# A change to a kernel

A Trainium2 kernel in Tile for eight cores. Each change is traced through the code before it is run; then its result is given, and at the end why.

## The inputs

From the reference program:

~~~python
D_MODEL = 1024
BATCH = 1
SEQ = 512
DEPTH = 2
HEAD_DIM = 64
ROT_DIM = HEAD_DIM // 4
ROPE_THETA = 500000.0
DIFF_HEADS = 4
DIFF_VDIM = 2 * HEAD_DIM
DIFF_QK_WIDTH = DIFF_HEADS * 2 * HEAD_DIM
DIFF_V_WIDTH = DIFF_HEADS * DIFF_VDIM
DIL_HEADS = 8
DIL_WIDTH = DIL_HEADS * HEAD_DIM
DIL_PATTERNS = ((128, 1), (512, 4), (2048, 16))
RNN_WIDTH = D_MODEL
LRU_BLOCKS = 16
LRU_BLOCK = RNN_WIDTH // LRU_BLOCKS
LRU_C = 8.0
CONV_WIDTH = 4
N_BRANCHES = 3
Q_BLOCK = 128
MEM_TOKENS = 256
XATTN_HEADS = 4
XATTN_HEAD_DIM = D_MODEL // XATTN_HEADS
FFN_HIDDEN = -(-8 * D_MODEL // (3 * 256)) * 256
DEEPNORM_ALPHA = (2 * DEPTH) ** 0.25
DEEPNORM_BETA = (8 * DEPTH) ** -0.25
LN_EPS = 1e-5
IN_SPLITS = (DIFF_QK_WIDTH, DIFF_QK_WIDTH, DIFF_V_WIDTH, RNN_WIDTH, RNN_WIDTH,
             DIL_WIDTH, DIL_WIDTH, DIL_WIDTH, N_BRANCHES * D_MODEL)
IN_WIDTH = sum(IN_SPLITS)
kernel_name = "hybrid_diffattn_rglru_dilated_deepnorm"
_drawn_inputs = setup_float32
def setup_float32(seed: int = 0) -> dict:
    key = jax.random.key(0)
    ks = iter(jax.random.split(key, 32))
    nrm = lambda shape, scale: jax.random.normal(next(ks), shape, jnp.float32) * scale
    L, D = DEPTH, D_MODEL
    u = jax.random.uniform(next(ks), (L, RNN_WIDTH), jnp.float32, minval=0.9, maxval=0.999)
    p = u ** (1.0 / LRU_C)
    lru_lambda = jnp.log(p) - jnp.log1p(-p)
    return {
        "x": nrm((BATCH, SEQ, D), 1.0),
        "mem": nrm((BATCH, MEM_TOKENS, D), 1.0),
        "w_in": nrm((L, D, IN_WIDTH), D ** -0.5),
        "lam_qk": nrm((L, 4, HEAD_DIM), 0.1),
        "diff_subln": 1.0 + nrm((L, DIFF_VDIM), 0.05),
        "conv_w": nrm((L, CONV_WIDTH, RNN_WIDTH), CONV_WIDTH ** -0.5),
        "conv_b": nrm((L, RNN_WIDTH), 0.01),
        "gate_w": nrm((L, 2, LRU_BLOCKS, LRU_BLOCK, LRU_BLOCK), LRU_BLOCK ** -0.5),
        "gate_b": nrm((L, 2, RNN_WIDTH), 0.01),
        "lru_lambda": lru_lambda,
        "w_br_a": nrm((L, DIFF_V_WIDTH, D), DIFF_V_WIDTH ** -0.5),
        "w_br_b": nrm((L, RNN_WIDTH, D), RNN_WIDTH ** -0.5),
        "w_br_c": nrm((L, DIL_WIDTH, D), DIL_WIDTH ** -0.5),
        "w_out": nrm((L, D, D), D ** -0.5 * DEEPNORM_BETA),
        "ln1_g": 1.0 + nrm((L, D), 0.02),
        "ln1_b": nrm((L, D), 0.02),
        "xq": nrm((L, D, D), D ** -0.5),
        "xkv": nrm((L, D, 2 * D), D ** -0.5),
        "xo": nrm((L, D, D), D ** -0.5 * DEEPNORM_BETA),
        "ln2_g": 1.0 + nrm((L, D), 0.02),
        "ln2_b": nrm((L, D), 0.02),
        "w_up": nrm((L, D, 2 * FFN_HIDDEN), D ** -0.5),
        "w_down": nrm((L, FFN_HIDDEN, D), FFN_HIDDEN ** -0.5 * DEEPNORM_BETA),
        "ln3_g": 1.0 + nrm((L, D), 0.02),
        "ln3_b": nrm((L, D), 0.02),
    }
def setup_float32(seed=0):
    import zlib
    import numpy as np
    out = dict(_drawn_inputs(seed))
    spreads = {}
    factors = {'diff_subln': 5.267, 'conv_b': 6.954, 'gate_b': 64.0}
    for name, (base, spread) in spreads.items():
        noise = np.random.default_rng([zlib.crc32(name.encode()), seed]).standard_normal(out[name].shape)
        drawn = base * np.exp(spread * noise) if base else spread * noise
        out[name] = __import__('jax').numpy.asarray(drawn.astype(out[name].dtype))
    for name, factor in factors.items():
        out[name] = (out[name] * factor).astype(out[name].dtype)
    return out
def setup_inputs():
    return {k: jnp.asarray(v).astype(jnp.bfloat16) for k, v in setup_float32(0).items()}
~~~

## The kernel

This version passes the check below. Lines that stand in the diff are not repeated here, as marked.

~~~python
import math
import numpy as np
import ml_dtypes
import concourse.bass as bass
from concourse import mybir
from concourse.kernels.custom_comms.mesh import tile_mesh_alltoall_device, tile_mesh_allgather_device
BF = mybir.dt.bfloat16
F32 = mybir.dt.float32
AF = mybir.ActivationFunctionType
ALU = mybir.AluOpType
AX = mybir.AxisListType
L = 2
ALPHA = (2 * L) ** 0.25
EPS = 1e-5
GROUPS = [list(range(8))]
NEG = -1.0e30
def input_shard_spec():
    return {}
def _tables():
    half = 8
    inv = 500000.0 ** (-2.0 * np.arange(half) / 16.0)
    ang = np.arange(512)[None, :] * inv[:, None]
    c = np.ones((64, 512))
    s = np.zeros((64, 512))
    c[0:8] = np.cos(ang)
    c[8:16] = np.cos(ang)
    s[0:8] = np.sin(ang)
    s[8:16] = np.sin(ang)
    c = np.concatenate([c, c], 0)
    s = np.concatenate([s, s], 0)
    perm = np.zeros((128, 128))
    for o in (0, 64):
        for d in range(8):
            perm[o + d + 8, o + d] = -1.0
            perm[o + d, o + d + 8] = 1.0
    ident = np.eye(128)
    q = np.arange(512)[:, None]
    k = np.arange(512)[None, :]
    d = q - k
    causal = d >= 0
    cnt = (causal & (d <= 128)).astype(int) + (causal & (d % 4 == 0)) + (causal & (d % 16 == 0))
    lc = np.where(cnt > 0, np.log(np.maximum(cnt, 1)), 0.0)
    hi = lc.astype(ml_dtypes.bfloat16).astype(np.float64)
    lo = np.where(cnt > 0, lc - hi, 0.0)
    hi = np.where(cnt > 0, hi, NEG)
    his, los = [], []
    for b in range(4):
        his.append(hi[b * 128:(b + 1) * 128, :(b + 1) * 128])
        los.append(lo[b * 128:(b + 1) * 128, :(b + 1) * 128])
    tri = np.where(causal[:128, :128], 0.0, NEG)
    big = np.concatenate([ident, perm, tri] + his + los, 1)
    return np.concatenate([c, s], 1).astype(np.float32), big.astype(ml_dtypes.bfloat16)
def kernel(tc, ins, outs):
    nc = tc.nc
    out = outs[0]
    cs_np, big_np = _tables()
    NB = big_np.shape[1]
    cs_d = nc.inline_tensor(cs_np, name="ropetab")
    big_d = nc.inline_tensor(big_np, name="bigtab")
    pid = nc.sync.partition_id()
    PE, DVE, ACT, GP = nc.tensor, nc.vector, nc.scalar, nc.gpsimd
    from contextlib import ExitStack
    es = ExitStack()
    with es:
        cp = es.enter_context(tc.sbuf_pool(name="const", bufs=1))
# ... lines 66 to 128 stand in the diff
        DVE.tensor_copy(vc[:], vps[:])
        def lnvec(j, l):
            g = ap2.tile([128, 8, 64], BF, name="lg", tag="lg")
            b = ap2.tile([128, 8, 64], BF, name="lb", tag="lb")
            GP.tensor_copy(g[:], vc[:, 32 * j + 8 * l:32 * j + 8 * l + 8].unsqueeze(2).to_broadcast([128, 8, 64]))
            GP.tensor_copy(b[:], vc[:, 32 * j + 16 + 8 * l:32 * j + 24 + 8 * l].unsqueeze(2).to_broadcast([128, 8, 64]))
            return g, b
        convd = cp.tile([128, L, 4, 128], BF, name="convd")
        for l in range(L):
            for t in range(4):
                GP.tensor_scalar(out=convd[:, l, t, :], in0=ident, scalar1=vc[:, 96 + 4 * l + t:97 + 4 * l + t], scalar2=1.0, op0=ALU.mult, op1=ALU.mult)
        hb = cp.tile([128, 4], F32, name="hb")
        DVE.tensor_scalar_mul(hb[:], vc[:, 104:108], 0.5)
        kap = cp.tile([128, 2], F32, name="kap")
        ACT.activation(kap[:], vc[:, 110:112], AF.Softplus, scale=-1.0)
        DVE.tensor_scalar_mul(kap[:], kap[:], -4.0)
        linit = [0.8 - 0.6 * math.exp(-0.3 * l) for l in range(L)]
        sg = cp.tile([128, L], F32, name="sg")
        for l in range(L):
            DVE.tensor_scalar_mul(sg[:, l:l + 1], vc[:, 112 + l:113 + l], 1.0 - linit[l])
        lamp = ap_.tile([128, L, 2, 64], F32, name="lamp", tag="t2")
        for l in range(L):
            DVE.tensor_mul(lamp[:, l], lam_t[:, l, 0::2, :], lam_t[:, l, 1::2, :])
        lams = cp.tile([128, L, 2], F32, name="lams")
        DVE.reduce_sum(lams[:], lamp[:], axis=AX.X)
        ACT.activation(lams[:], lams[:], AF.Exp)
        nlam = cp.tile([128, L], F32, name="nlam")
        for l in range(L):
            DVE.scalar_tensor_tensor(out=nlam[:, l:l + 1], in0=lams[:, l, 1:2], scalar=-linit[l], in1=lams[:, l, 0:1], op0=ALU.add, op1=ALU.subtract)
        ones = cp.tile([128, 128], BF, name="ones")
        DVE.memset(ones[:], 1.0 / 1024.0)
        ones2 = cp.tile([128, 128], BF, name="ones2")
# ... lines 161 to 187 stand in the diff
            wk, wq = x1[:, 0], x1[:, 1]
# ... lines 189 to 198 stand in the diff
                for k in range(8):
                    PE.transpose(p[:, k, :], wq[:, k, e * 128:(e + 1) * 128], ident)
                DVE.tensor_copy(wqT[:, e, :], p[:].rearrange("p a b -> p (a b)"))
            KT = ap_.tile([128, 2, 128], BF, name="KT", tag="KT")
            VT = ap_.tile([128, 2, 128], BF, name="VT", tag="VT")
            for (w, dst, sc) in ((wk, KT, 1.0 / 16.0), (wv, VT, 1.0)):
                p = ps([128, 2, 128])
                for e in range(2):
                    for k in range(8):
                        PE.matmul(p[:, e, :], lhsT=w[:, k, e * 128:(e + 1) * 128], rhs=memT[:, k, :], start=k == 0, stop=k == 7)
                ACT.activation(dst[:], p[:], AF.Copy, scale=sc)
            As = ap_.tile([128, 8, 128], BF, name="As", tag="As")
            for hf in range(2):
                p = ps([128, 4, 128])
                for i in range(4):
                    dtile = hf * 4 + i
                    for e in range(2):
                        PE.matmul(p[:, i, :], lhsT=wqT[:, e, dtile * 128:(dtile + 1) * 128], rhs=KT[:, e, :], start=e == 0, stop=e == 1)
                DVE.tensor_copy(As[:, hf * 4:hf * 4 + 4, :], p[:])
            Bs = ap_.tile([128, 1024], BF, name="Bs", tag="Bs")
            for n in range(2):
                p = ps()
                for e in range(2):
                    PE.matmul(p[:], lhsT=VT[:, e, :], rhs=wo[:, e, n * 512:(n + 1) * 512], start=e == 0, stop=e == 1)
# ... lines 223 to 241 stand in the diff
            s = ins["w_up"][l].rearrange("(k p) c -> p k c", p=128)
            nc.sync.dma_start(out=wu[:, :, 0:352], in_=s[:, :, bass.ds(pid * 352, 352)])
            nc.sync.dma_start(out=wu[:, :, 352:704], in_=s[:, :, bass.ds(pid * 352 + 2816, 352)])
# ... lines 245 to 259 stand in the diff
            DVE.tensor_copy(mean[:], st[:, 0:64])
            nm2 = ap_.tile([128, 64], F32, name="nm2", tag="nm2")
            DVE.scalar_tensor_tensor(out=nm2[:], in0=mean[:], scalar=-1.0, in1=mean[:], op0=ALU.mult, op1=ALU.mult)
# ... lines 263 to 287 stand in the diff
                p = proj(128 * i)
                r16 = ap2.tile([128, 512], BF, name="r16", tag="r16")
                ACT.activation(r16[:], p[:], AF.Copy, scale=0.125 if i == 0 else 1.0)
                pq = ps()
                PE.matmul(pq[:], lhsT=perm, rhs=r16[:], start=True, stop=True)
                a1 = ap_.tile([128, 512], F32, name="a1", tag="y")
                a2 = ap_.tile([128, 512], F32, name="a2", tag="t1")
                t = ap_.tile([128, 512], BF, name=f"qk{i}", tag=f"qk{i}")
                GP.tensor_tensor(out=a1[:], in0=r16[:], in1=cs[:, 0, :], op=ALU.mult)
                DVE.tensor_tensor(out=a2[:], in0=pq[:], in1=cs[:, 1, :], op=ALU.mult)
# ... lines 298 to 303 stand in the diff
                for k in range(8):
                    for rr in range(2):
                        PE.matmul(p[64 * rr:64 * rr + 64, :], lhsT=xT[:, 2 * t + rr, k, :], rhs=w[:, k, 256:448], start=k == 0, stop=k == 7)
                ACT.copy(V[:, t, 0:192], p[:])
                GP.tensor_copy(V[:, t, 192:256], V[:, t, 128:192])
            s1 = ap_.tile([128, 8, 4, 64], BF, name="s1", tag="A4")
            s2 = ap_.tile([128, 8, 2, 64], BF, name="s2", tag="s2")
            rxp = proj(448)
            xr = ap_.tile([128, 515], BF, name="xr", tag="xr")
            DVE.memset(xr[:, 0:3], 0.0)
            ACT.copy(xr[:, 3:515], rxp[:])
            xcp = ps()
            for t in range(4):
                PE.matmul(xcp[:], lhsT=convd[:, l, t, :], rhs=xr[:, t:t + 512], start=t == 0, stop=t == 3)
            xc = ap_.tile([128, 512], F32, name="xc", tag="xc")
            DVE.tensor_scalar(out=xc[:], in0=xcp[:], scalar1=vc[:, 108 + l:109 + l], scalar2=None, op0=ALU.add)
            xc16 = ap_.tile([128, 512], BF, name="xc16", tag="xc16")
            GP.tensor_copy(xc16[:], xc[:])
            tg = []
            for g in range(2):
                p = ps()
                PE.matmul(p[:], lhsT=bd[:, l, g, :], rhs=xc16[:], start=True, stop=True)
                t = ap_.tile([128, 512], F32, name=f"tg{g}", tag=f"tg{g}")
                ACT.activation(t[:], p[:], AF.Tanh, scale=0.5, bias=hb[:, 2 * l + g:2 * l + g + 1])
                tg.append(t)
            kp = kap[:, l:l + 1]
            a = ap_.tile([128, 512], F32, name="a", tag="a")
            ACT.activation(a[:], tg[0][:], AF.Exp, scale=kp, bias=kp)
            th = ap_.tile([128, 512], F32, name="th", tag="th")
            ACT.activation(th[:], tg[0][:], AF.Tanh, scale=kp, bias=kp)
# ... lines 334 to 354 stand in the diff
                    else:
                        PE.matmul(sp[:], lhsT=ident, rhs=big[:, hioff[b]:hioff[b] + n], start=False, stop=False)
# ... lines 357 to 387 stand in the diff
                    PE.matmul(pB[:, m, :], lhsT=wb[:, k, m * 128:(m + 1) * 128], rhs=r1[:, k, 3, :], start=k == 0, stop=k == 7)
            mB = ap_.tile([128, 8, 64], F32, name="mB", tag="tg1")
            DVE.tensor_tensor(out=mB[:], in0=pB[:], in1=r1[:, :, 1, :], op=ALU.mult)
# ... lines 391 to 397 stand in the diff
            oa = ap_.tile([128, 4, 64], F32, name="oa", tag="z")
# ... lines 399 to 415 stand in the diff
            mA = ap_.tile([128, 8, 64], F32, name="mA", tag="xc")
# ... lines 417 to 423 stand in the diff
            return layer_norm(hp, x16, 0, l)
# ... lines 425 to 434 stand in the diff
            rsum = ap2.tile([128, 2], F32, name="xrs", tag="xrs")
            for h in range(2):
                ACT.activation(P[:, h, :], sp[:, h, :], AF.Exp, bias=nm[:, h:h + 1], accum_out=rsum[:, h:h + 1])
# ... lines 438 to 450 stand in the diff
            return layer_norm(hp, x16, 1, l)
        def gather_x(x16):
            xT = ap_.tile([128, 8, 8, 64], BF, name="xT", tag="xT")
            tile_mesh_allgather_device(tc, xT[:].rearrange("p r k t -> p r (k t)"), x16[:].rearrange("p k t -> p (k t)"), "R p f -> S p R f", replica_groups=GROUPS)
            return xT
        def ffn(l, x16):
            xT = gather_x(x16)
            wu, wd = ffw[l]
            act = ap_.tile([128, 3, 512], BF, name="act", tag="act")
# ... lines 460 to 481 stand in the diff
                    (DVE.tensor_copy if i % 2 == 0 else ACT.copy)(snd[:, :, i, :], p[:].rearrange("p (s t) -> p s t", s=8))
                tile_mesh_alltoall_device(tc, rcv.rearrange("p r a b -> p r (a b)"), snd[:].rearrange("p r a b -> p r (a b)"), replica_groups=GROUPS)
# ... lines 484 to 505 stand in the diff
        xo = ap_.tile([64, 1024], BF, name="xo", tag="Bs")
        DVE.tensor_copy(xo[:], p[:])
        xg = wp.tile([64, 8, 1024], BF, name="xg", tag="Aa")
        tile_mesh_allgather_device(tc, xg[:], xo[:], "R p f -> S p R f", replica_groups=GROUPS)
        nc.sync.dma_start(out=out[0].rearrange("(r t) d -> t r d", t=64), in_=xg[:])
~~~

## The check

Each version is built for the chip and then run in the instruction-level simulator with its race detector on. The run must end, and the outputs must be finite and agree with the reference within bounds. A version can fail by a data race, a semaphore race, a deadlock, NaN or inf, wrong values, a read of memory that it has not written, or a refusal by the build. The simulator fills memory that was never written with NaN and refuses most reads of bytes that still belong to an earlier tile. Tile gives a tile its slot at its first write; tiles of one tag take their slots in the order in which the code first writes them, while other ready work may be reordered; a deadlock over slots is found when the kernel is built.

## Change 1, to the kernel above

~~~diff
--- before.py
+++ after.py
@@ -66,63 +66,80 @@
         wp = es.enter_context(tc.sbuf_pool(name="wts", bufs=1))
         ap_ = es.enter_context(tc.sbuf_pool(name="act", bufs=1))
         ap2 = es.enter_context(tc.sbuf_pool(name="act2", bufs=2))
-        pp = es.enter_context(tc.psum_pool(name="ps", bufs=8))
-        def ps(shape=(128, 512), dt=F32):
-            return pp.tile(list(shape), dt, name="ps", tag="ps")
-        xin = wp.tile([128, 4, 1024], BF, name="xin", tag="Aa")
-        win = [None] * L
-        def load_win(l):
-            w = wp.tile([128, 8, 1088], BF, name="win", tag="win")
-            src = ins["w_in"][l].rearrange("(k p) c -> p k c", p=128)
-            def ld(o, off, n):
-                nc.sync.dma_start(out=w[:, :, o:o + n], in_=src[:, :, off])
-            ld(0, bass.ds(pid * 64, 64), 64)
-            ld(64, bass.ds(pid * 64 + 3584, 64), 64)
-            ld(128, bass.ds(pid * 64 + 512, 64), 64)
-            ld(192, bass.ds(pid * 64 + 4096, 64), 64)
-            ld(256, bass.ds((pid // 2) * 128 + 1024, 128), 128)
-            ld(384, bass.ds(pid * 64 + 4608, 64), 64)
-            ld(448, bass.ds(pid * 128 + 1536, 128), 128)
-            ld(576, bass.ds(pid * 128 + 2560, 128), 128)
-            for i in range(3):
-                ld(704 + i * 128, bass.ds(pid * 128 + 5120 + 1024 * i, 128), 128)
-            win[l] = w
+        pp = es.enter_context(tc.psum_pool(name="ps", bufs=1))
+        PB = {"M": 3, "S": 3, "T": 1, "O": 1}
+        def ps(shape=(128, 512), dt=F32, tag="M"):
+            return pp.tile(list(shape), dt, name="ps" + tag, tag="ps" + tag, bufs=PB[tag])
+        def after(dma, inst):
+            tc.add_manual_dep(dma.ins, inst.ins.name, mybir.DependencyInfo(mybir.DependencyClass.Sync, mybir.DependencyReason.DATA), reason="dma order")
+        apid = nc.scalar.partition_id()
         big = cp.tile([128, NB], BF, name="big")
-        nc.gpsimd.dma_start(out=big[:], in_=big_d[:, :])
+        nc.sync.dma_start(out=big[:, 0:384], in_=big_d[:, 0:384])
         ident = big[:, 0:128]
         perm = big[:, 128:256]
         tri = big[:, 256:384]
         hioff = [384, 512, 768, 1152]
         looff = [384 + 1280, 512 + 1280, 768 + 1280, 1152 + 1280]
+        xin = wp.tile([128, 4, 1024], BF, name="xin", tag="Aa")
         for t in range(4):
             nc.sync.dma_start(out=xin[:, t, :], in_=ins["x"][0, t * 128:(t + 1) * 128, :])
-        load_win(0)
+        win = [None] * L
+        def win_pieces(l):
+            w = wp.tile([128, 8, 1088], BF, name="win", tag="win")
+            win[l] = w
+            src = ins["w_in"][l].rearrange("(k p) c -> p k c", p=128)
+            def ld(o, off, n):
+                return nc.sync.dma_start(out=w[:, :, o:o + n], in_=src[:, :, off])
+            return [
+                lambda: ld(0, bass.ds(pid * 64, 64), 64),
+                lambda: ld(64, bass.ds(pid * 64 + 3584, 64), 64),
+                lambda: ld(128, bass.ds(pid * 64 + 512, 64), 64),
+                lambda: ld(192, bass.ds(pid * 64 + 4096, 64), 64),
+                lambda: ld(256, bass.ds((pid // 2) * 128 + 1024, 128), 128),
+                lambda: ld(384, bass.ds(pid * 64 + 4608, 64), 64),
+                lambda: ld(448, bass.ds(pid * 128 + 1536, 128), 128),
+                lambda: ld(576, bass.ds(pid * 128 + 2560, 128), 128),
+                lambda: ld(704, bass.ds(pid * 128 + 5120, 128), 128),
+                lambda: ld(832, bass.ds(pid * 128 + 6144, 128), 128),
+                lambda: ld(960, bass.ds(pid * 128 + 7168, 128), 128)]
+        wpc = win_pieces(0)
+        for f in wpc[0:4]:
+            f()
         cs = cp.tile([128, 2, 512], F32, name="cs")
-        nc.gpsimd.dma_start(out=cs[:].rearrange("p a b -> p (a b)"), in_=cs_d[:, :])
-        xown = ap_.tile([64, 1024], BF, name="xown", tag="Bs")
-        nc.sync.dma_start(out=xown[:], in_=ins["x"][0, bass.ds(pid * 64, 64), :])
+        nc.sync.dma_start(out=cs[:].rearrange("p a b -> p (a b)"), in_=cs_d[:, :])
+        nc.sync.dma_start(out=big[:, 384:NB], in_=big_d[:, 384:NB])
+        for f in wpc[4:]:
+            f()
+        xT = ap_.tile([128, 8, 8, 64], BF, name="xT", tag="xT")
+        for t in range(4):
+            p = ps([128, 8, 2, 64], BF)
+            for k in range(8):
+                PE.transpose(p[:, k].rearrange("p a b -> p (a b)"), xin[:, t, k * 128:(k + 1) * 128], ident)
+            for rr in range(2):
+                (DVE.tensor_copy if rr == 0 else ACT.copy)(xT[:, 2 * t + rr], p[:, :, rr, :])
+        x16 = ap2.tile([128, 8, 64], BF, name="x16", tag="x16")
         vec = cp.tile([128, 128], BF, name="vec")
         DVE.memset(vec[:], 0.0)
         lnn = ["ln1_g", "ln1_b", "ln2_g", "ln2_b", "ln3_g", "ln3_b"]
         for i, n in enumerate(lnn):
-            nc.sync.dma_start(out=vec[16 * i:16 * i + 16, :], in_=ins[n][:, :].rearrange("l (k p) -> (l k) p", p=128))
-        sl = bass.ds(pid * 128, 128)
-        for l in range(L):
-            nc.sync.dma_start(out=vec[96 + 4 * l:100 + 4 * l, :], in_=ins["conv_w"][l, :, sl])
-            nc.sync.dma_start(out=vec[104 + 2 * l:106 + 2 * l, :], in_=ins["gate_b"][l, :, sl])
-        nc.sync.dma_start(out=vec[108:110, :], in_=ins["conv_b"][:, sl])
-        nc.sync.dma_start(out=vec[110:112, :], in_=ins["lru_lambda"][:, sl])
-        nc.sync.dma_start(out=vec[112:114, :], in_=ins["diff_subln"][:, :])
+            nc.scalar.dma_start(out=vec[16 * i:16 * i + 16, :], in_=ins[n][:, :].rearrange("l (k p) -> (l k) p", p=128))
+        sl = bass.ds(apid * 128, 128)
+        for l in range(L):
+            nc.scalar.dma_start(out=vec[96 + 4 * l:100 + 4 * l, :], in_=ins["conv_w"][l, :, sl])
+            nc.scalar.dma_start(out=vec[104 + 2 * l:106 + 2 * l, :], in_=ins["gate_b"][l, :, sl])
+        nc.scalar.dma_start(out=vec[108:110, :], in_=ins["conv_b"][:, sl])
+        nc.scalar.dma_start(out=vec[110:112, :], in_=ins["lru_lambda"][:, sl])
+        nc.scalar.dma_start(out=vec[112:114, :], in_=ins["diff_subln"][:, :])
         lam_t = ap_.tile([128, L, 4, 64], BF, name="lam_t", tag="t3")
         for l in range(L):
-            nc.sync.dma_start(out=lam_t[:, l], in_=ins["lam_qk"][l:l + 1].to_broadcast([128, 4, 64]) if False else ins["lam_qk"][l].flatten().partition_broadcast(128).rearrange("p (a b) -> p a b", a=4))
+            nc.scalar.dma_start(out=lam_t[:, l], in_=ins["lam_qk"][l:l + 1].to_broadcast([128, 4, 64]) if False else ins["lam_qk"][l].flatten().partition_broadcast(128).rearrange("p (a b) -> p a b", a=4))
         bd = cp.tile([128, L, 2, 128], BF, name="bd")
         DVE.memset(bd[:], 0.0)
         for i in range(2):
             for l in range(L):
-                nc.sync.dma_start(
+                nc.scalar.dma_start(
                     out=bd[64 * i:64 * i + 64, l, :, 64 * i:64 * i + 64],
-                    in_=ins["gate_w"][l, :, bass.ds(pid * 2 + i, 1), :, :].rearrange("g n c d -> c (g n) d"))
+                    in_=ins["gate_w"][l, :, bass.ds(apid * 2 + i, 1), :, :].rearrange("g n c d -> c (g n) d"))
         vps = ps([128, 128], BF)
         PE.transpose(vps[:], vec[:], ident)
         vc = cp.tile([128, 128], F32, name="vc")
@@ -161,27 +178,24 @@
         DVE.memset(ones2[:], 1.0 / 128.0)
         epsc = cp.tile([128, 1], F32, name="epsc")
         DVE.memset(epsc[:], EPS)
-        xT = ap_.tile([128, 8, 8, 64], BF, name="xT", tag="xT")
-        for t in range(4):
-            p = ps([128, 8, 2, 64], BF)
+        def own_x():
+            xown = ap_.tile([64, 1024], BF, name="xown", tag="Bs")
+            nc.sync.dma_start(out=xown[:], in_=ins["x"][0, bass.ds(pid * 64, 64), :])
+            p = ps([128, 8, 64], BF)
             for k in range(8):
-                PE.transpose(p[:, k].rearrange("p a b -> p (a b)"), xin[:, t, k * 128:(k + 1) * 128], ident)
-            for rr in range(2):
-                (DVE.tensor_copy if rr == 0 else ACT.copy)(xT[:, 2 * t + rr], p[:, :, rr, :])
-        p = ps([128, 8, 64], BF)
-        for k in range(8):
-            PE.transpose(p[:, k, :], xown[:, k * 128:(k + 1) * 128], ident[0:64, 0:64])
-        x16 = ap2.tile([128, 8, 64], BF, name="x16", tag="x16")
-        DVE.tensor_copy(x16[:], p[:])
+                PE.transpose(p[:, k, :], xown[:, k * 128:(k + 1) * 128], ident[0:64, 0:64])
+            DVE.tensor_copy(x16[:], p[:])
         memT = cp.tile([128, 8, 128], BF, name="memT")
-        memr = ap_.tile([128, 1024], BF, name="memr", tag="As")
-        nc.sync.dma_start(out=memr[:], in_=ins["mem"][0, bass.ds((pid % 2) * 128, 128), :])
-        p = ps([128, 8, 128], BF)
-        for k in range(8):
-            PE.transpose(p[:, k, :], memr[:, k * 128:(k + 1) * 128], ident)
-        DVE.tensor_copy(memT[:], p[:])
+        def prep_mem():
+            memr = ap_.tile([128, 1024], BF, name="memr", tag="As")
+            nc.sync.dma_start(out=memr[:], in_=ins["mem"][0, bass.ds((pid % 2) * 128, 128), :])
+            p = ps([128, 8, 128], BF)
+            for k in range(8):
+                PE.transpose(p[:, k, :], memr[:, k * 128:(k + 1) * 128], ident)
+            DVE.tensor_copy(memT[:], p[:])
         AB = [None] * L
-        def xprep(l):
+        xw = {}
+        def load_xw(l, gate=None):
             hd = (pid // 2) * 256
             x1 = wp.tile([128, 2, 8, 256], BF, name="x1", tag="wu")
             x2 = wp.tile([128, 4096], BF, name="x2", tag="wd")
@@ -189,10 +203,15 @@
             wv = x2[:, 0:2048].rearrange("p (k c) -> p k c", k=8)
             wo = x2[:, 2048:4096].rearrange("p (e c) -> p e c", e=2)
             kv = ins["xkv"][l].rearrange("(k p) c -> p k c", p=128)
-            nc.sync.dma_start(out=wk, in_=kv[:, :, bass.ds(hd, 256)])
+            xw[l] = (wk, wq, wv, wo)
+            d0 = nc.sync.dma_start(out=wk, in_=kv[:, :, bass.ds(hd, 256)])
             nc.sync.dma_start(out=wq, in_=ins["xq"][l].rearrange("(k p) c -> p k c", p=128)[:, :, bass.ds(hd, 256)])
             nc.sync.dma_start(out=wv, in_=kv[:, :, bass.ds(hd + 1024, 256)])
             nc.sync.dma_start(out=wo, in_=ins["xo"][l, bass.ds(hd, 256), :].rearrange("(e p) c -> p e c", p=128))
+            if gate is not None:
+                after(d0, gate)
+        def xprep(l):
+            wk, wq, wv, wo = xw[l]
             wqT = ap_.tile([128, 2, 1024], BF, name="wqT", tag="wqT")
             for e in range(2):
                 p = ps([128, 8, 128], BF)
@@ -223,19 +242,18 @@
                 ACT.copy(Bs[:, n * 512:(n + 1) * 512], p[:])
             Aa = wp.tile([128, 8, 1024], BF, name="Aa", tag="Aa")
             Ba = wp.tile([128, 8, 1024], BF, name="Ba", tag="Ba")
-            tile_mesh_allgather_device(tc, Aa[:], As[:].rearrange("p k m -> p (k m)"), "R p f -> S p R f", replica_groups=GROUPS)
-            tile_mesh_allgather_device(tc, Ba[:], Bs[:], "R p f -> S p R f", replica_groups=GROUPS)
+            tile_mesh_allgather_device(tc, Aa[:], As[:].rearrange("p k m -> p (k m)"), "R p f -> S p R f", replica_groups=GROUPS, stream="ab")
+            tile_mesh_allgather_device(tc, Ba[:], Bs[:], "R p f -> S p R f", replica_groups=GROUPS, stream="ab")
             AB[l] = (Aa, Ba)
-        def load_br(l):
-            wa = wp.tile([128, 4, 1024], BF, name="wa", tag="wa")
-            wb = wp.tile([128, 8, 1024], BF, name="wb", tag="wb")
-            wc = wp.tile([128, 4, 1024], BF, name="wc", tag="wc")
-            wo = wp.tile([128, 8, 1024], BF, name="wo", tag="wo")
-            for (t, nm, n) in ((wb, "w_br_b", 8), (wa, "w_br_a", 4), (wc, "w_br_c", 4), (wo, "w_out", 8)):
-                s = ins[nm][l].rearrange("(k p) c -> p k c", p=128)
+        def load_br(l, names, gate=None):
+            for nm, n in names:
+                t = wp.tile([128, n, 1024], BF, name=nm, tag=nm)
+                src = ins[nm][l].rearrange("(k p) c -> p k c", p=128)
                 for i in range(0, n, 2):
-                    nc.sync.dma_start(out=t[:, i:i + 2, :], in_=s[:, i:i + 2, :])
-            return wa, wb, wc, wo
+                    d = nc.sync.dma_start(out=t[:, i:i + 2, :], in_=src[:, i:i + 2, :])
+                    if gate is not None and i == 0:
+                        after(d, gate)
+                brw[l, nm] = t
         def load_ffn(l):
             wu = wp.tile([128, 8, 704], BF, name="wu", tag="wu")
             wd = wp.tile([128, 3, 1024], BF, name="wd", tag="wd")
@@ -245,15 +263,20 @@
             nc.sync.dma_start(out=wd[:, 0:2, :], in_=ins["w_down"][l, bass.ds(pid * 352, 256), :].rearrange("(k p) c -> p k c", p=128))
             nc.sync.dma_start(out=wd[0:96, 2, :], in_=ins["w_down"][l, bass.ds(pid * 352 + 256, 96), :])
             return wu, wd
+        def rstd_act(dst, var):
+            ACT.activation(dst, var, AF.Ln)
+            ACT.activation(dst, dst, AF.Exp, scale=-0.5)
         def layer_norm(hps, x16, j, l):
             g, b = lnvec(j, l)
             y = ap_.tile([128, 8, 64], F32, name="y", tag="y")
             ys = ap_.tile([128, 8, 2, 64], BF, name="ys", tag="ys")
             hv = hps[:].rearrange("p (k t) -> p k t", k=8)
-            DVE.scalar_tensor_tensor(out=y[:], in0=x16[:], scalar=ALPHA, in1=hv, op0=ALU.mult, op1=ALU.add)
-            ACT.activation(ys[:, :, 1, :], y[:], AF.Square)
-            DVE.tensor_copy(ys[:, :, 0, :], y[:])
-            st = ps([128, 128])
+            st = ps([128, 128], tag="T")
+            H = [slice(0, 4), slice(4, 8)]
+            for h in H:
+                DVE.scalar_tensor_tensor(out=y[:, h], in0=x16[:, h], scalar=ALPHA, in1=hv[:, h], op0=ALU.mult, op1=ALU.add)
+                ACT.activation(ys[:, h, 1, :], y[:, h], AF.Square)
+                DVE.tensor_copy(ys[:, h, 0, :], y[:, h])
             for k in range(8):
                 PE.matmul(st[:], lhsT=ones[:], rhs=ys[:, k].rearrange("p a b -> p (a b)"), start=k == 0, stop=k == 7)
             mean = ap_.tile([128, 64], F32, name="mean", tag="mean")
@@ -263,25 +286,28 @@
             var = ap_.tile([128, 64], F32, name="var", tag="var")
             DVE.tensor_tensor(out=var[:], in0=st[:, 64:128], in1=nm2[:], op=ALU.add)
             DVE.tensor_scalar(out=var[:], in0=var[:], scalar1=0.0, scalar2=EPS, op0=ALU.max, op1=ALU.add)
-            sd = ap_.tile([128, 64], F32, name="sd", tag="sd")
-            ACT.activation(sd[:], var[:], AF.Sqrt)
             rs = ap_.tile([128, 64], F32, name="rs", tag="rs")
-            DVE.reciprocal(rs[:], sd[:])
+            rstd_act(rs[:], var[:])
             t1 = ap_.tile([128, 8, 64], F32, name="t1", tag="t1")
             t2 = ap_.tile([128, 8, 64], BF, name="t2", tag="t2")
             t3 = ap_.tile([128, 8, 64], BF, name="t3", tag="t3")
             xn = ap2.tile([128, 8, 64], BF, name="x16", tag="x16")
-            DVE.tensor_tensor(out=t1[:], in0=y[:], in1=mean[:].unsqueeze(1).to_broadcast([128, 8, 64]), op=ALU.subtract)
-            DVE.tensor_tensor(out=t2[:], in0=t1[:], in1=rs[:].unsqueeze(1).to_broadcast([128, 8, 64]), op=ALU.mult)
-            DVE.tensor_tensor(out=t3[:], in0=t2[:], in1=g[:], op=ALU.mult)
-            DVE.tensor_tensor(out=xn[:], in0=t3[:], in1=b[:], op=ALU.add)
+            mb = mean[:].unsqueeze(1).to_broadcast([128, 4, 64])
+            rb = rs[:].unsqueeze(1).to_broadcast([128, 4, 64])
+            for h in H:
+                DVE.tensor_tensor(out=t1[:, h], in0=y[:, h], in1=mb, op=ALU.subtract)
+            for h in H:
+                DVE.tensor_tensor(out=t2[:, h], in0=t1[:, h], in1=rb, op=ALU.mult)
+                DVE.tensor_tensor(out=t3[:, h], in0=t2[:, h], in1=g[:, h], op=ALU.mult)
+                DVE.tensor_tensor(out=xn[:, h], in0=t3[:, h], in1=b[:, h], op=ALU.add)
             return xn
         def mixer(l, xT, x16):
             w = win[l]
             def proj(o, n=128):
                 p = ps([n, 512])
                 for k in range(8):
-                    PE.matmul(p[:], lhsT=w[:, k, o:o + n], rhs=xT[:, :, k, :], start=k == 0, stop=k == 7)
+                    gi = PE.matmul(p[:], lhsT=w[:, k, o:o + n], rhs=xT[:, :, k, :], start=k == 0, stop=k == 7)
+                gates_i.setdefault(("qk", l), gi)
                 return p
             qk = []
             for i in range(2):
@@ -298,6 +324,9 @@
                 DVE.tensor_tensor(out=t[:], in0=a1[:], in1=a2[:], op=ALU.add)
                 qk.append(t)
             qT, kT = qk
+            if l > 0:
+                load_br(l, BR_R, gates_i["qk", l])
+                load_xw(l)
             V = ap_.tile([128, 4, 256], BF, name="V", tag="act")
             for t in range(4):
                 p = ps([128, 192])
@@ -334,21 +363,13 @@
             z = ap_.tile([128, 512], F32, name="z", tag="z")
             GP.tensor_tensor(out=z[:], in0=a[:], in1=a[:], op=ALU.mult)
             DVE.scalar_tensor_tensor(out=z[:], in0=z[:], scalar=1.0, in1=th[:], op0=ALU.add, op1=ALU.mult)
-            ACT.activation(z[:], z[:], AF.Sqrt, scale=-1.0)
-            DVE.scalar_tensor_tensor(out=xc[:], in0=tg[1][:], scalar=1.0, in1=xc[:], op0=ALU.add, op1=ALU.mult)
-            DVE.scalar_tensor_tensor(out=z[:], in0=xc[:], scalar=0.5, in1=z[:], op0=ALU.mult, op1=ALU.mult)
-            hs = ap_.tile([128, 512], F32, name="hs", tag="tg0")
-            DVE.tensor_tensor_scan(hs[:], a[:], z[:], 0.0, ALU.mult, ALU.add)
-            rgp = proj(576)
-            ge = ap_.tile([128, 512], F32, name="ge", tag="th")
-            ACT.activation(ge[:], rgp[:], AF.Gelu_apprx_tanh)
-            DVE.tensor_tensor(out=s1[:, :, 3, :], in0=hs[:].rearrange("p (s t) -> p s t", s=8), in1=ge[:].rearrange("p (s t) -> p s t", s=8), op=ALU.mult)
-            ops = [ps(), ps()]
+            DVE.tensor_scalar(out=z[:], in0=z[:], scalar1=-1.0, scalar2=1e-18, op0=ALU.mult, op1=ALU.max)
             for b in range(4):
+                po = ps([128, 2, 128], tag="O")
                 n = (b + 1) * 128
                 for t in range(2):
                     p0 = 64 * t
-                    sp = ps([128, n])
+                    sp = ps([128, n], tag="S")
                     PE.matmul(sp[:], lhsT=qT[p0:p0 + 64, b * 128:b * 128 + 128], rhs=kT[p0:p0 + 64, 0:n], start=True, stop=False)
                     if t == 0:
                         PE.matmul(sp[:, b * 128:n], lhsT=ident, rhs=tri, start=False, stop=True)
@@ -357,31 +378,47 @@
                         PE.matmul(sp[:], lhsT=ident, rhs=big[:, looff[b]:looff[b] + n], start=False, stop=True)
                     nm = ap2.tile([128, 1], F32, name="nm", tag="nm")
                     DVE.reduce_max(nm[:], sp[:], axis=AX.X, negate=True)
-                    P = ap2.tile([128, 512], BF, name="P", tag="P")
+                    P = ap2.tile([128, 512], BF, name="P", tag="P", bufs=3)
                     rsum = ap2.tile([128, 1], F32, name="rsum", tag="rsum")
                     ACT.activation(P[:, 0:n], sp[:], AF.Exp, bias=nm[:], accum_out=rsum[:])
                     ri = ap2.tile([128, 1], F32, name="ri", tag="ri")
                     DVE.reciprocal(ri[:], rsum[:])
                     DVE.tensor_scalar_mul(P[:, 0:n], P[:, 0:n], ri[:])
-                    tp = ps([128, 4, 128], BF)
+                    tp = ps([128, 4, 128], BF, tag="T")
                     for jb in range(b + 1):
                         PE.transpose(tp[:, jb, :], P[:, jb * 128:(jb + 1) * 128], ident)
                     PT = ap2.tile([128, 4, 128], BF, name="PT", tag="PT")
                     DVE.tensor_copy(PT[:, 0:b + 1, :], tp[:, 0:b + 1, :])
                     for jb in range(b + 1):
-                        PE.matmul(ops[t][:, b * 128:b * 128 + 128], lhsT=V[:, jb, 128 * t:128 * t + 128], rhs=PT[:, jb, :], start=jb == 0, stop=jb == b)
-            for t in range(2):
-                ACT.copy(s2[:, :, t, :], ops[t][:].rearrange("p (s t) -> p s t", s=8))
+                        PE.matmul(po[:, t, :], lhsT=V[:, jb, 128 * t:128 * t + 128], rhs=PT[:, jb, :], start=jb == 0, stop=jb == b)
+                ACT.copy(s2[:, 2 * b:2 * b + 2, :, :].rearrange("p s a t -> p a s t"), po[:].rearrange("p a (s t) -> p a s t", s=2))
+            rgp = proj(576)
+            ge = ap_.tile([128, 512], F32, name="ge", tag="th")
+            gx = ap_.tile([128, 512], F32, name="gx", tag="tg0")
+            ACT.activation(ge[:], rgp[:], AF.Square)
+            ACT.copy(gx[:], rgp[:])
+            GP.tensor_scalar(out=ge[:], in0=ge[:], scalar1=0.044715, scalar2=1.0, op0=ALU.mult, op1=ALU.add)
+            GP.tensor_tensor(out=ge[:], in0=ge[:], in1=gx[:], op=ALU.mult)
+            ACT.activation(ge[:], ge[:], AF.Tanh, scale=0.7978845608028654)
+            DVE.scalar_tensor_tensor(out=gx[:], in0=ge[:], scalar=1.0, in1=gx[:], op0=ALU.add, op1=ALU.mult)
+            DVE.scalar_tensor_tensor(out=xc[:], in0=tg[1][:], scalar=1.0, in1=xc[:], op0=ALU.add, op1=ALU.mult)
             for g in range(3):
                 p = proj(704 + 128 * g)
                 t = ap2.tile([128, 512], F32, name="gt", tag="gt")
                 ACT.activation(t[:], p[:], AF.Tanh, scale=0.5)
                 GP.tensor_scalar(out=s1[:, :, g, :], in0=t[:].rearrange("p (s t) -> p s t", s=8), scalar1=0.5, scalar2=0.5, op0=ALU.mult, op1=ALU.add)
+            ACT.activation(z[:], z[:], AF.Ln)
+            ACT.activation(z[:], z[:], AF.Exp, scale=0.5)
+            DVE.scalar_tensor_tensor(out=z[:], in0=xc[:], scalar=0.5, in1=z[:], op0=ALU.mult, op1=ALU.mult)
+            hs = ap_.tile([128, 512], F32, name="hs", tag="th")
+            DVE.tensor_tensor_scan(hs[:], a[:], z[:], 0.0, ALU.mult, ALU.add)
+            DVE.scalar_tensor_tensor(out=s1[:, :, 3, :], in0=hs[:].rearrange("p (s t) -> p s t", s=8), scalar=0.5, in1=gx[:].rearrange("p (s t) -> p s t", s=8), op0=ALU.mult, op1=ALU.mult)
+            xprep(l)
             r1 = ap_.tile([128, 8, 4, 64], BF, name="r1", tag="B4")
             r2 = ap_.tile([128, 8, 2, 64], BF, name="r2", tag="r2")
             tile_mesh_alltoall_device(tc, r1[:].rearrange("p r a b -> p r (a b)"), s1[:].rearrange("p r a b -> p r (a b)"), replica_groups=GROUPS)
             tile_mesh_alltoall_device(tc, r2[:].rearrange("p r a b -> p r (a b)"), s2[:].rearrange("p r a b -> p r (a b)"), replica_groups=GROUPS)
-            wa, wb, wc, wo = brw[l]
+            wa, wb, wc, wo = (brw[l, n] for n in ("w_br_a", "w_br_b", "w_br_c", "w_out"))
             pB = ps([128, 8, 64])
             for m in range(8):
                 for k in range(8):
@@ -391,7 +428,7 @@
             oc = ap_.tile([128, 4, 64], BF, name="oc", tag="oc")
             DVE.tensor_copy(oc[0:64], r2[0:64, 0::2, 1, :])
             DVE.tensor_copy(oc[64:128], r2[64:128, 1::2, 1, :])
-            pC = ps([128, 8, 64])
+            pC = ps([128, 8, 64], tag="S")
             for m in range(8):
                 for k in range(4):
                     PE.matmul(pC[:, m, :], lhsT=wc[:, k, m * 128:(m + 1) * 128], rhs=oc[:, k, :], start=k == 0, stop=k == 3)
@@ -399,17 +436,17 @@
             DVE.scalar_tensor_tensor(out=oa[:], in0=r2[:, 1::2, 0, :], scalar=nlam[:, l:l + 1], in1=r2[:, 0::2, 0, :], op0=ALU.mult, op1=ALU.add)
             osq = ap_.tile([128, 4, 64], BF, name="osq", tag="osq")
             ACT.activation(osq[:], oa[:], AF.Square)
-            mps = ps([128, 4, 64])
+            mps = ps([128, 4, 64], tag="T")
             PE.matmul(mps[:].rearrange("p a b -> p (a b)"), lhsT=ones2[:], rhs=osq[:].rearrange("p a b -> p (a b)"), start=True, stop=True)
             rsd = ap_.tile([128, 4, 64], F32, name="rsd", tag="tg0")
-            ACT.activation(rsd[:], mps[:], AF.Sqrt, bias=epsc[:])
-            DVE.reciprocal(rsd[:], rsd[:])
+            ACT.activation(rsd[:], mps[:], AF.Ln, bias=epsc[:])
+            ACT.activation(rsd[:], rsd[:], AF.Exp, scale=-0.5)
             oan = ap_.tile([128, 4, 64], BF, name="oan", tag="oan")
             DVE.scalar_tensor_tensor(out=oan[:], in0=oa[:], scalar=sg[:, l:l + 1], in1=rsd[:], op0=ALU.mult, op1=ALU.mult)
             mC = ap_.tile([128, 8, 64], F32, name="mC", tag="a")
             DVE.tensor_tensor(out=mC[:], in0=pC[:], in1=r1[:, :, 2, :], op=ALU.mult)
             GP.tensor_tensor(out=mC[:], in0=mC[:], in1=mB[:], op=ALU.add)
-            pA = ps([128, 8, 64])
+            pA = ps([128, 8, 64], tag="S")
             for m in range(8):
                 for k in range(4):
                     PE.matmul(pA[:, m, :], lhsT=wa[:, k, m * 128:(m + 1) * 128], rhs=oan[:, k, :], start=k == 0, stop=k == 3)
@@ -417,7 +454,7 @@
             DVE.tensor_tensor(out=mA[:], in0=pA[:], in1=r1[:, :, 0, :], op=ALU.mult)
             mg = ap_.tile([128, 8, 64], BF, name="mg", tag="xc16")
             DVE.tensor_tensor(out=mg[:], in0=mA[:], in1=mC[:], op=ALU.add)
-            hp = ps()
+            hp = ps(tag="O")
             for m in range(8):
                 for k in range(8):
                     PE.matmul(hp[:, m * 64:(m + 1) * 64], lhsT=wo[:, k, m * 128:(m + 1) * 128], rhs=mg[:, k, :], start=k == 0, stop=k == 7)
@@ -425,10 +462,11 @@
         def xattn(l, x16):
             Aa, Ba = AB[l]
             Av = Aa[:].rearrange("p r (k m) -> p r k m", k=8)
-            sp = ps([128, 2, 256])
+            sp = ps([128, 2, 256], tag="S")
             for k in range(8):
                 for h in range(2):
-                    PE.matmul(sp[64 * h:64 * h + 64].rearrange("p a b -> p (a b)"), lhsT=x16[:, k, :], rhs=Av[:, 4 * h:4 * h + 4, k, :], start=k == 0, stop=k == 7)
+                    gi = PE.matmul(sp[64 * h:64 * h + 64].rearrange("p a b -> p (a b)"), lhsT=x16[:, k, :], rhs=Av[:, 4 * h:4 * h + 4, k, :], start=k == 0, stop=k == 7)
+            gates_i["sc", l] = gi
             nm = ap2.tile([128, 2], F32, name="xnm", tag="xnm")
             DVE.reduce_max(nm[:], sp[:], axis=AX.X, negate=True)
             P = ap_.tile([128, 2, 256], BF, name="xP", tag="qk0")
@@ -438,13 +476,13 @@
             DVE.reciprocal(rsum[:], rsum[:])
             for h in range(2):
                 DVE.tensor_scalar_mul(P[:, h, :], P[:, h, :], rsum[:, h:h + 1])
-            tp = ps([128, 4, 128], BF)
+            tp = ps([128, 4, 128], BF, tag="T")
             Pf = P[:].rearrange("p a b -> p (a b)")
             for j in range(4):
                 PE.transpose(tp[:, j, :], Pf[:, j * 128:(j + 1) * 128], ident)
             PT = ap_.tile([128, 4, 2, 64], BF, name="xPT", tag="qk1")
             DVE.tensor_copy(PT[:].rearrange("p a b c -> p a (b c)"), tp[:])
-            hp = ps()
+            hp = ps(tag="O")
             for m in range(8):
                 for r in range(8):
                     PE.matmul(hp[:, m * 64:(m + 1) * 64], lhsT=Ba[:, r, m * 128:(m + 1) * 128], rhs=PT[:, r % 4, r // 4, :], start=r == 0, stop=r == 7)
@@ -460,22 +498,23 @@
             for f in range(3):
                 n = 128 if f < 2 else 96
                 pg = ps([n, 512])
-                pu = ps([n, 512])
+                pu = ps([n, 512], tag="S")
                 for (p, o) in ((pg, 0), (pu, 352)):
                     for k in range(8):
-                        PE.matmul(p[:], lhsT=wu[:, k, o + f * 128:o + f * 128 + n], rhs=xT[:, :, k, :], start=k == 0, stop=k == 7)
+                        gi = PE.matmul(p[:], lhsT=wu[:, k, o + f * 128:o + f * 128 + n], rhs=xT[:, :, k, :], start=k == 0, stop=k == 7)
+                gates_i.setdefault(("up", l), gi)
                 t = ap2.tile([128, 512], F32, name="gt", tag="gt")
                 ACT.activation(t[0:n], pg[:], AF.Tanh, scale=0.5)
                 DVE.scalar_tensor_tensor(out=t[0:n], in0=t[0:n], scalar=1.0, in1=pg[:], op0=ALU.add, op1=ALU.mult)
                 DVE.scalar_tensor_tensor(out=act[0:n, f, :], in0=t[0:n], scalar=0.5, in1=pu[:], op0=ALU.mult, op1=ALU.mult)
-            hp = ps()
+            hp = ps(tag="O")
             rcv2 = ap_.tile([128, 2, 8, 4, 64], BF, name="rcv2", tag="xT")
             for hf in range(2):
                 snd = ap_.tile([128, 8, 4, 64], BF, name="snd", tag=("A4", "B4")[hf])
                 rcv = rcv2[:, hf]
                 for i in range(4):
                     m = hf * 4 + i
-                    p = ps()
+                    p = ps(tag="MS"[i % 2])
                     for k in range(3):
                         n = 128 if k < 2 else 96
                         PE.matmul(p[:], lhsT=wd[0:n, k, m * 128:(m + 1) * 128], rhs=act[0:n, k, :], start=k == 0, stop=k == 2)
@@ -484,22 +523,27 @@
                 for r in range(8):
                     PE.matmul(hp[:, hf * 256:hf * 256 + 256], lhsT=ident, rhs=rcv[:, r].rearrange("p a b -> p (a b)"), start=r == 0, stop=r == 7)
             return layer_norm(hp, x16, 2, l)
-        brw, ffw = {}, {}
-        xprep(0)
-        brw[0] = load_br(0)
-        ffw[0] = load_ffn(0)
-        for l in range(L):
+        BR_B = [("w_br_b", 8)]
+        BR_R = [("w_br_c", 4), ("w_br_a", 4), ("w_out", 8)]
+        brw, ffw, gates_i = {}, {}, {}
+        load_br(0, BR_B + BR_R)
+        prep_mem()
+        own_x()
+        load_xw(0)
+        for l in range(L):
+            x16 = mixer(l, xT, x16)
+            ffw[l] = load_ffn(l)
+            x16n = xattn(l, x16)
+            x16 = x16n
             if l + 1 < L:
-                load_win(l + 1)
-            x16 = mixer(l, xT, x16)
-            if l + 1 < L:
-                brw[l + 1] = load_br(l + 1)
-            x16 = xattn(l, x16)
+                load_br(l + 1, BR_B, gates_i["sc", l])
             x16 = ffn(l, x16)
             if l + 1 < L:
+                for i, f in enumerate(win_pieces(l + 1)):
+                    d = f()
+                    if i == 0:
+                        after(d, gates_i["up", l])
                 xT = gather_x(x16)
-                xprep(l + 1)
-                ffw[l + 1] = load_ffn(l + 1)
         p = ps([64, 1024], BF)
         for k in range(8):
             PE.transpose(p[:, k * 128:(k + 1) * 128], x16[:, k, :], ident)
~~~

### Trace

1. Hunks in the diff's order.
 - PSUM pool: one tag `ps` with 8 bufs becomes `psM` 3, `psS` 3, `psT` 1, `psO` 1. `after`, `apid`, split loads of `big`, and `win_pieces` are added. The `xT` transposes move up, and the vector loads move to the ACT queue.
 - `own_x` and `prep_mem` take over inline code, and `load_xw` takes over the loads of `xprep`. The tags Bs, As, wu, wd, Aa and Ba stay. The branch weights get tags by name, and the two gathers of `xprep` get `stream="ab"`.
 - `layer_norm` works in halves, and its Sqrt plus reciprocal becomes Ln and Exp. Tag `sd` goes.
 - `mixer`: attention moves ahead of the scan, `po` replaces `ops`, `P` gets 3 bufs, gelu is built from Tanh, and `xprep(l)` sits before the all-to-alls.
 - `xattn` and `ffn` get PSUM tags and gates. The driver loop reorders the loads.

2. PSUM space. 3+3+1+1 = 8 banks. The largest F32 tile is [128,512], 2048 bytes, and `[128, 8, 2, 64]` in BF is 2048 bytes. `po` [128,2,128] F32 is 1024 bytes. Each tile fits one bank.

3. SBUF space is tight, so the bytes per partition are added up.
 - Weights: Aa 16384, Ba 16384, win 17408, wu 11264, wd 8192, and the four branch weights 16384+8192+8192+16384. That makes 118784.
 - Constants: big 5888, cs 4096, vec 256, vc 512, bd 1024, convd 2048, ones and ones2 512, memT 2048, six small tiles about 192. That makes 16576.
 - Pool `act` before the change is about 60192, and `act2` about 14656.
 - The old total is about 210208. The third `P` adds 1024 and the lost `sd` frees 256, giving 210976. The Trainium skill puts usable space at about 208 KiB, which is 212992. It fits, with about 2 KiB left.

4. Startup. Are the bytes there before the first read? `ident` lies in `big[:, 0:384]`, which the first DMA writes, and columns 384 to NB come from the second DMA into the same tile. `xin[:, t, :]` is written for t = 0..3 before the transposes. `win` pieces 0..3 fill columns 0 to 255 and pieces 4..10 fill 256 to 1087: 256+128, 384+64, 448+128, 576+128, 704+128, 832+128, 960+128 = 1088. All are covered. `vec` gets its memset before the ACT DMAs, so rows 114 to 127 are zero. Offsets on the ACT queue use `apid`, read on that engine, and those on SP use `pid`.

5. Names. `own_x` writes `x16[:]` through the closure. At its call `x16` is still the startup tile, because `x16 = mixer(...)` runs later. `gates_i`, `brw`, `BR_R` and `ffw` are assigned before any call that uses them. `("qk", l)` is set in the first `proj`, before `load_br(l, BR_R, gates_i["qk", l])`. `("sc", 0)` is set in `xattn(0)` before `BR_B` is loaded, and `("up", 0)` in `ffn(0)` before the win pieces. No key is missing.

6. Single-slot tags over both layers. wu: x1(0), wu(0), x1(1), wu(1). x1(0) is read in `xprep(0)` inside `mixer(0)`, and `load_ffn(0)` follows the mixer. wu(0) is read in `ffn(0)`, and `load_xw(1)` runs inside `mixer(1)`. wd follows the same pattern. Aa: xin, Aa(0), Aa(1), xg, each after the former's reads. Bs: xown, Bs(0), Bs(1), xo. As: memr, As(0), As(1). win(1) is first written after `mixer(0)`. `w_br_b`(1) is written after `xattn(0)`, when wb(0) has been consumed. Could a release need a later writer in the same tag? No chain found here asks for that.

7. The gates. Does `after` close a cycle? The first DMA for `w_br_b`(1) waits for the scores of layer 0, which do not need it. The first win(1) piece waits for the first up-projection of layer 0. The first DMA of each `BR_R`(1) weight waits for the qk projection of layer 1, which needs xT and win(1). Read the other way, the matmul would wait for a DMA whose slot was freed by `mixer(0)`, and that is no cycle either.

8. Tags th, tg0, tg1 and z. th: `th`, then `ge`, then `hs`. `th` is last read in the `z` product, and `ge` in `gx = (ge+1)*gx`, which precedes the scan into `hs`. tg0: `tg[0]` (read by the Exp and Tanh), then `gx` (read by the product into s1), then `rsd`. tg1: `tg[1]` is read for `xc`, then `mB`. Each successor comes after the last reader in code, and no reader needs the successor.

9. Attention over O, T and S.
 - b=0: `po` is written at t=0 by one matmul (jb=0, start and stop), then at t=1, then the ACT copy reads it. b=1 has two matmuls per t, b=3 has four.
 - Could the `start` of t=1 hurt the t=0 half, which shares the bank? The clear removes bits and not data, by the Trainium skill's PSUM page. The t=0 group ends at `stop=jb == b` before t=1 begins in code order, and the one `tp` slot makes t=1's PT come later.
 - `po(b+1)` waits for the copy of `po(b)`. That copy needs only `po(b)`, so nothing locks.
 - The copy indexes s2[:, 2b:2b+2] as p,a,s,t with extents 2,2,64, and po as a,(s t) with s=2. For b=3 it covers slices 6 and 7. The layout equals the old one.
 - `tp` is read only at 0:b+1, the part written.

10. O and T elsewhere. `hp` of the mixer, of xattn and of ffn follow each other. Each is released by the y reads of `layer_norm`, while `st` uses T. `mps`, the xattn `tp` and `st` take T in turn. In `ffn`, `hp` is held over both halves, and the p tiles alternate M and S, so they need no O slot. No lock arises.

11. Arithmetic. Old: z = sqrt(-(a²+1)·th). New: z is negated, clamped at 1e-18, then exp(0.5·ln z). These agree, and the clamp keeps Ln finite. Gelu: 0.044715·x²+1, times x, Tanh of 0.79788 times that, (1+tanh)·x, and the 0.5 enters in the s1 product. This is the tanh form. `xc` is multiplied by (tg1+1) after `xc16` and the conv reads. rstd = exp(-0.5·ln(var+eps)), with var clamped before EPS is added. `rsd` takes EPS as the bias `epsc`.

12. Operand legality. GP works on `ge`, `gx` and `t`, all in SBUF; `rgp` is read only by ACT. The `scalar_tensor_tensor` lines with `hv`, `pg` or `pu` have one PSUM input each. Layer norm halves: y, ys, t1, t2, t3 and xn are covered by 0:4 and 4:8, and `mb` and `rb` have 4 in the middle dim. xn takes the other x16 slot of two.

13. Collectives. Could `stream="ab"` mix increments with the all-to-alls? All cores issue the same sequence, and the separate stream carries only the As and Bs gathers, in order. As(1) and Bs(1) are rewritten one layer later. How the library keeps its semaphores is not shown, so this stays a residual doubt without a printed failing line.

14. Weighing. No fault was found. The riskiest new access is the shared `po` bank with two groups, closed by the finished t=0 group. The slot chains of wu, wd and Aa end in reads already issued, and the SBUF sum leaves about 2 KiB. What is left is the unseen code of the collectives and the thin space margin. The forecast is a pass.

Verdict before the run: it passes the check (chance of passing: 78 in 100).

### Result

The version was refused by the build.

~~~text
ValueError: Not enough space for pool "act2" with 17.3125 kb per partition, max_allocated=0 in MemoryType.SB. There was 17.125 kb per partition left
Pool allocated at kernel.py:76
~~~

## Trying a fix

The build says that pool `act2` needs 17.3125 kb per partition and finds 17.125 kb left, so it lacks 192 bytes. The printed tiles give that need: `lg`, `lb`, `x16`, `r16` and `PT` take 2048 bytes each in two slots, `gt` 4096, and `P` with `bufs=3` 3072, which makes 17408. Five tiny tags in two slots, padded to 32 bytes, add 320. Step 3 took about 14656 for the old pool, where the same count gives 16704. The third `P` slot adds 1024 and the dropped `sd` returns only 256, so that slot sets the refusal off. A repair has to supply 192 bytes. `vec` occupies 256 bytes of the constant pool all along, though only the startup transpose reads it. Giving it the equally large `rs` slot frees them and keeps three `P` slots.

~~~diff
--- before.py
+++ after.py
@@ -119,5 +119,5 @@
                 (DVE.tensor_copy if rr == 0 else ACT.copy)(xT[:, 2 * t + rr], p[:, :, rr, :])
         x16 = ap2.tile([128, 8, 64], BF, name="x16", tag="x16")
-        vec = cp.tile([128, 128], BF, name="vec")
+        vec = ap_.tile([128, 128], BF, name="vec", tag="rs")
         DVE.memset(vec[:], 0.0)
         lnn = ["ln1_g", "ln1_b", "ln2_g", "ln2_b", "ln3_g", "ln3_b"]
~~~

The constant pool shrinks by 256 bytes and `act` does not grow, so 17.375 kb face the needed 17.3125 kb and 64 bytes remain. `vec` is written and transposed at startup, and `rs` is first written in the first `layer_norm`, so the slot cannot lock. The thin margin would matter if a collective took space of its own. Faults hidden by the refusal, in the PSUM slots or the two streams, remain the larger risk. Chance of passing: 73 in 100.

The patched version passed the check.

The run confirms that moving `vec` into the `rs` slot removes the shortage and that no second fault stops the check; it was not run on a chip. The patch cures the fault for the check and keeps three `P` slots. It gives up a private place for `vec`, so the first write of `rs` must follow the startup transpose. The equally large `mean` or `var` slot in the same pool looks usable as well, untested.

## Why change 1 failed

The rule that decides the case is the build's: it places a pool only if its tags, each `bufs` times its largest padded tile, fit in what the other open SBUF pools leave.

Before the change the old `act2` fitted with 576 spare bytes: `sd` still held its 256, but `P` had only two slots. The change's net growth of 768 bytes used up that spare room and fell 192 short.

On a chip. The build refuses this version, so no program exists and nothing reaches a chip.

The trace in hindsight. Step 3 went wrong. It wrote "`act2` about 14656" without listing the tags, which is 2048 too low, the size of one two-slot tag of 1024-byte tiles.

The step's other summands (118784, 16576, and 59936 for `act` without `sd`) recount exactly, but its totals 210208 and 210976 carry the same error. Those three summands total 195296; adding the 17728 bytes of the new `act2` gives 213024, 32 above the step's own limit of 212992. Listing the tags would therefore have put the sum over that limit before the run, where the trace saw about 2 KiB left. The message implies 160 bytes less room than that limit; no printed line accounts for them, and the Trainium skill's SBUF page gives its 208 KiB as an approximate figure.

"It fits, with about 2 KiB left" is false, and so is step 14's "the SBUF sum leaves about 2 KiB". Step 14 called the margin thin but did not recheck the sum.

To carry over. When a change raises `bufs` on a tag, adds a tag or enlarges a tag's largest tile, and the SBUF total lies within a few KiB of the limit, list every tag of every SBUF pool with its slot count and padded size instead of carrying an approximate pool total.
